# A change to a kernel

A Trainium2 kernel in Tile. Each change is traced through the code before it is run; then its result is given, and at the end why.

## The inputs

From the reference program:

~~~python
D_MODEL = 1024
BATCH = 1
SEQ = 256
DEPTH = 2
GRID_W = 64
CTX_LEN = 256
HEAD_DIM = 64
N_HEADS_TOTAL = D_MODEL // HEAD_DIM
A_HEADS = N_HEADS_TOTAL // 2
A_KV_HEADS = A_HEADS // 4
A_REP = A_HEADS // A_KV_HEADS
B_HEADS = N_HEADS_TOTAL // 4
C_HEADS = N_HEADS_TOTAL // 4
DIFF_DIM = HEAD_DIM // 2
WIN_H_MAX = 8
WIN_W = 16
Q_BLOCK = 128
FFN_DIM = ((8 * D_MODEL // 3 + 127) // 128) * 128
ROPE_THETA = 10000.0
EPS = 1e-6
IN_SIZES = (A_HEADS * HEAD_DIM, A_KV_HEADS * HEAD_DIM, A_KV_HEADS * HEAD_DIM,
            B_HEADS * HEAD_DIM, B_HEADS * HEAD_DIM, B_HEADS * HEAD_DIM,
            C_HEADS * HEAD_DIM, C_HEADS * HEAD_DIM, C_HEADS * HEAD_DIM)
IN_COLS = A_HEADS * HEAD_DIM + 2 * A_KV_HEADS * HEAD_DIM + 3 * B_HEADS * HEAD_DIM + 3 * C_HEADS * HEAD_DIM
N_META = 16
BLOCK = 128
N_PAD = BLOCK - N_META
FOX_HEADS = 8
FOX_HEAD_DIM = D_MODEL // 16
FOX_WIDTH = FOX_HEADS * FOX_HEAD_DIM
GLA_HEADS = 4
GLA_WIDTH = D_MODEL // 2
GLA_DK = GLA_DV // 2
def setup_inputs(seed=0):
    out = dict(first_inputs(seed))
    for name, value in second_inputs(seed + 1).items():
        if name != "x":
            out[name + "_2"] = value
    return out
def setup_inputs(seed=0):
    import zlib
    import numpy as np
    out = dict(_drawn_inputs(seed))
    spreads = {}
    factors = {'g_norm1': 8.0,
     'gq_a': 8.0,
     'gk_a': 8.0,
     'gq_b': 8.0,
     'gk_b': 8.0,
     'rpb_b': 8.0,
     'gq_c': 8.0,
     'gk_c': 8.0,
     'lambda_q1': 6.446,
     'lambda_k1': 5.477,
     'lambda_q2': 5.983,
     'lambda_k2': 3.208,
     'g_subln': 22.815,
     'g_norm2': 5.505,
     'conv_b': 5.971,
     'g_gla_out_2': 95.966,
     'g_post_ffn1_2': 24.032,
     'g_pre_ffn2_2': 22.549,
     'g_post_ffn2_2': 45.577,
     'w_alpha_up_2': 4.149,
     'b_alpha_2': 8.0,
     'b_f_2': 64.0,
     'g_pre_ffn1_2': 8.0,
     'g_pre_mix_2': 8.0,
     'g_post_mix_2': 26.657}
    for name, (base, spread) in spreads.items():
        noise = np.random.default_rng([zlib.crc32(name.encode()), seed]).standard_normal(out[name].shape)
        drawn = base * np.exp(spread * noise) if base else spread * noise
        out[name] = __import__('jax').numpy.asarray(drawn.astype(out[name].dtype))
    for name, factor in factors.items():
        out[name] = (out[name] * factor).astype(out[name].dtype)
    return out
~~~

## The kernel

This version passes the check below. Parts that the changes do not touch are left out, as marked.

~~~python
import math
from contextlib import ExitStack
import numpy as np
import concourse.bass as bass
import concourse.tile as tile
from concourse import mybir
F32 = mybir.dt.float32
F32R = mybir.dt.float32r
U8 = mybir.dt.uint8
AF = mybir.ActivationFunctionType
ALU = mybir.AluOpType
AX = mybir.AxisListType
P = 128
EPS = 1e-6
MASKED = -1.0e30
KC = 8
MM = 5
KD = 22
TX, TC, TM = 256, 256, 16
TH = TM + TX
_VEC = [
    ("b_ada", 48), ("g_norm1", 8), ("g_norm2", 8), ("conv_w0", 44), ("conv_w1", 44), ("conv_w2", 44),
    ("conv_b", 44), ("gq_a", 1), ("gk_a", 1), ("gq_b", 1), ("gk_b", 1), ("gq_c", 1), ("gk_c", 1),
    ("g_subln", 1), ("b_alpha", 2), ("b_f", 1), ("g_gla", 4), ("g_pre1", 8), ("g_post1", 8),
    ("g_prem", 8), ("g_postm", 8), ("g_pre2", 8), ("g_post2", 8),
]
_VOFF = {}
_n = 0
for _k, _w in _VEC:
    _VOFF[_k] = (_n, _w)
    _n += _w
NVEC = _n
_CON = [("ident", 128), ("ones", 128), ("ones128", 128), ("bd64", 128), ("bd32", 128), ("causal", 128)]
_COFF = {}
_n = 0
for _k, _w in _CON:
    _COFF[_k] = (_n, _w)
    _n += _w
NCON = _n
_CON1 = [("ca", 256), ("sa", 256), ("cc", 256), ("sc", 256), ("winmask", 64), ("rev", 128)]
_COFF1 = {}
_n = 0
for _k, _w in _CON1:
    _COFF1[_k] = (_n, _w)
    _n += _w
NCON1 = _n
IN1 = ("kc", "vc", "qc", "kc", "vc", "qc", "kb", "vb", "qb", "kb", "vb", "qb", "ka", "va", "qa", "qa", "qa", "qa")
LEVELS = (64, 32, 16, 8, 4, 2, 1)
def _constants():
    c, c1 = np.zeros((P, NCON), np.float32), np.zeros((P, NCON1), np.float32)
    def put(name, a):
        d, (o, w) = (c, _COFF[name]) if name in _COFF else (c1, _COFF1[name])
        d[:, o:o + w] = a
    i = np.arange(P)
    put("ident", np.eye(P))
    put("ones", np.full((P, P), 1.0 / 1024))
    put("ones128", np.full((P, P), 1.0 / 128))
    put("bd64", (i[:, None] // 64 == i[None, :] // 64) / 64.0)
    put("bd32", (i[:, None] // 32 == i[None, :] // 32) / 32.0)
    t = np.arange(TX)
    row, col = (t // 64).astype(np.float32), (t % 64).astype(np.float32)
    for nm, dim in (("a", 64), ("c", 32)):
        half = dim // 2
        inv = (np.float32(10000.0) ** (-np.arange(0, half, 2, dtype=np.float32) / np.float32(half))).astype(np.float32)
        ang = np.concatenate([row[:, None] * inv, col[:, None] * inv], -1).astype(np.float32)
        d = i % dim
        put("c" + nm, np.cos(ang).T[d // 2])
        put("s" + nm, np.sin(ang).T[d // 2] * np.where(d % 2 == 0, -1.0, 1.0)[:, None])
    qc = 63 - (i % 64)
    st = np.clip(qc - 8, 0, 48)
    kc = np.arange(64)
    put("winmask", np.where((kc[None] >= st[:, None]) & (kc[None] < st[:, None] + 16), 0.0, MASKED))
    put("causal", np.where(i[None, :] <= i[:, None], 0.0, MASKED))
    m = np.zeros((P, 8, P), np.float32)
    m[:, 0] = np.eye(P)
    s, q = i[:, None], i[None, :]
    for n, h in enumerate(LEVELS):
        m[:, n + 1] = (s // (2 * h) == q // (2 * h)) & (s // h % 2 == 0) & (q // h % 2 == 1)
    rev = np.zeros((P, P), np.float32)
    rev[i, (i // 64) * 64 + 63 - i % 64] = 1.0
    put("rev", rev)
    return c, c1, m.reshape(P, 8 * P)
def prep(v):
    f = lambda a: np.ascontiguousarray(a)
    d = {}
    def fm(a):
        n = a.shape[0]
        return a.reshape(n, KC, P).transpose(2, 1, 0)
# ... lines 89 to 94 left out
    d["w_ada"] = f(v["w_ada"])
    def tiles(w):
        l, k, m = w.shape
        return f(w.reshape(l, k // P, P, m // P, P).transpose(0, 3, 2, 1, 4).reshape(l, m // P, P, k))
    qa = np.concatenate([np.arange(64) + 64 * h for j in range(4) for h in (j, 4 + j)])
    w_in = v["w_in"]
    o = 512
    wk = {"ka": w_in[:, :, o:o + 128], "va": w_in[:, :, o + 128:o + 256]}
    o = 768
    for n in ("qb", "kb", "vb", "qc", "kc", "vc"):
        wk[n] = w_in[:, :, o:o + 256]
        o += 256
    wk["qa"] = w_in[:, :, :512][:, :, qa]
    parts = []
    for i, n in enumerate(IN1):
        j = IN1[:i].count(n)
        parts.append(wk[n][:, :, j * P:(j + 1) * P])
    d["w1_in"] = tiles(np.concatenate(parts, -1))
    d["w1_out"] = tiles(np.concatenate([v["w_out"][:, :512][:, qa], v["w_out"][:, 512:]], 1))
    d["w1_up"] = tiles(v["w_up"])
    d["w1_dn"] = tiles(v["w_down"])
    w = v["w_in_2"]
    c0 = np.cumsum([0, 512, 512, 512, 8, 256, 256, 512, 16, 512, 1024, 1024])
# ... lines 118 to 120 left out
    small[:, :, 32:48] = ga
    d["w2_in"] = tiles(np.concatenate([small, gq, gk, gv, fk, fv, fq, gr, ma, mb], -1))
    d["w2_fg"] = tiles(np.concatenate([v["w_fox_o_2"], v["w_gla_o_2"]], 1))
    d["w2_out"] = tiles(v["w_out_2"])
    for n in ("1", "2"):
        d["w2_up" + n] = tiles(v[f"w_ffn{n}_gu_2"])
        d["w2_dn" + n] = tiles(v[f"w_ffn{n}_down_2"])
    wal = np.zeros((2, 32, 256), np.float32)
    wal[:, :16] = v["w_alpha_up_2"]
    d["walpha"] = wal
    vec = np.zeros((2, P, NVEC), np.float32)
    def put(name, a):
        off, n = _VOFF[name]
        vec[:, :, off:off + n] = a.reshape(2, n, P).transpose(0, 2, 1)
# ... lines 135 to 142 left out
    for n in ("gq_c", "gk_c"):
        put(n, np.concatenate([v[n]] * 4, -1))
    put("g_subln", np.concatenate([v["g_subln"]] * 2, -1))
    put("b_alpha", v["b_alpha_2"])
    put("b_f", np.concatenate([v["b_f_2"], np.zeros((2, 120), np.float32)], -1))
# ... lines 148 to 151 left out
    d["vec"] = f(vec.transpose(1, 0, 2).reshape(P, 2 * NVEC))
    d["lamv"] = f(np.stack([v["lambda_q1"], v["lambda_k1"], v["lambda_q2"], v["lambda_k2"]], 1).reshape(1, 256))
    rp = np.zeros((2, 15, 4, 128), np.float32)
    rp[:, :, :, 48:79] = v["rpb_b"].transpose(0, 2, 1, 3)
# ... lines 156 to 158 left out
class Kern:
    def __init__(self, tc, ctx, A, out, dbg=None):
        self.tc, self.nc, self.A, self.out, self.dbg = tc, tc.nc, A, out, dbg or {}
        self.ctx = ctx
        self.pc = self.pool(ctx, "const", 1)
# ... lines 164 to 173 left out
    def pool(self, ctx, name, bufs, **k):
        return ctx.enter_context(self.tc.tile_pool(name=name, bufs=bufs, **k))
    def n(self, dt=F32, cols=512):
        return self.pool_n.tile([P, cols], dt, tag="n", name="n_t")
    def q(self, dt=F32, cols=2 * TH):
        return self.pool_q.tile([P, cols], dt, tag="q", name="q_t")
    def t(self, dt=F32, cols=544):
        return self.pool_t.tile([P, cols], dt, tag="t", name="t_t")
    def s(self, cols, dt=F32):
        return self.pool_s.tile([P, cols], dt, tag="s", name="s_t")
    def mmp(self):
        return self.ps_mm.tile([P, 512], F32, tag="mm", name="mm_t")
    def atp(self):
        return self.ps_at.tile([P, 512], F32, tag="at", name="at_t")
    def dump(self, name, ap):
        if name in self.dbg:
            self.nc.gpsimd.dma_start(self.dbg[name], ap)
    def vec(self, l, name, i=0, n=1):
        o, _ = _VOFF[name]
        o += l * NVEC + i
        return self.VEC[:, o:o + n]
    def con(self, name):
        if name in _COFF:
            o, w = _COFF[name]
            return self.CON[:, o:o + w]
        o, w = _COFF1[name]
        return self.CON1[:, o:o + w]
    def table(self, name):
        return self.tc.keep_in_program_order(self.nc.scalar.preload_act_table_set(name)).ins
    def table_exp(self):
        return self.table("natural_log_exp_and_others")
    def table_silu(self):
        return self.table("silu_and_others")
    def table_sigmoid(self):
        return self.table("sigmoid_and_others")
    def weight(self, ap):
        nc, k = self.nc, ap.shape[-1]
        raw = self.pool_w.tile([P, KC * P], F32, tag="raw", name="raw_t")
        hi = self.pool_w.tile([P, KC * P], F32R, tag="hi", name="hi_t")
        lo = self.pool_w.tile([P, KC * P], F32R, tag="lo", name="lo_t")
        nc.sync.dma_start(raw[:, :k], ap)
        nc.scalar.activation(hi[:, :k], raw[:, :k], AF.Copy)
        nc.vector.tensor_tensor(lo[:, :k], raw[:, :k], hi[:, :k].bitcast(F32), ALU.subtract)
        return hi, lo
    def mm1(self, ps, w, k, x, start, stop):
        (hi, lo), (xh, xl) = w, x
        wh, wl = hi[:, k * P:(k + 1) * P], lo[:, k * P:(k + 1) * P]
        self.nc.tensor.matmul(ps, wh, xh, start=start, stop=False)
        self.nc.tensor.matmul(ps, wh, xl, start=False, stop=False)
        self.last_mm = self.nc.tensor.matmul(ps, wl, xh, start=False, stop=stop).ins
    def mm(self, ps, w, xs, first=True, last=True, order=None):
        order = order or range(len(xs))
        for i, k in enumerate(order):
            self.mm1(ps, w, k, xs[k], first and i == 0, last and i == len(xs) - 1)
    def gemm(self, tiles, done, head=3, hook=None, order=None, fill=None, ws=None):
        order = order or range(KC)
        ws = ws or [self.weight(t[0]) for t in tiles[:head]]
        pss = [self.mmp()[:, :t[2]] for t in tiles[:head]]
        for i, k in enumerate(order):
            for w, ps, t in zip(ws, pss, tiles):
                self.mm1(ps, w, k, t[1][k], i == 0, i == KC - 1)
        if hook:
            hook()
        for i, ps in enumerate(pss):
            done(i, ps)
        for i, t in list(enumerate(tiles))[head:]:
            if i == head and self.behind:
                with self.tc.issue_after(self.behind[0]), self.tc.issue_after(self.behind[1]):
                    w = self.weight(t[0])
                self.behind = None
            else:
                w = self.weight(t[0])
            ps = self.mmp()[:, :t[2]]
            self.mm(ps, w, t[1], order=order)
            done(i, ps)
            if fill:
                fill()
    def split(self, src, hi, lo):
        self.nc.scalar.activation(hi, src, AF.Copy)
        self.nc.vector.tensor_tensor(lo, src, hi.bitcast(F32), ALU.subtract)
    def rsq(self, ms, n, first=None, then=None):
        nc = self.nc
# ... lines 256 to 259 left out
        nc.scalar.activation(l, y, AF.Square)
        if first is not None:
            nc.vector.tensor_tensor(first, first, y, ALU.mult)
        nc.vector.scalar_tensor_tensor(l, ms, EPS, l, ALU.add, ALU.mult)
        if first is not None:
            nc.vector.scalar_tensor_tensor(first, l, -3.0, first, ALU.add, ALU.mult)
            then()
# ... lines 267 to 270 left out
    def stat_new(self, n, eng=None):
        st = self.Stat()
        st.n, st.c, st.acc, st.eng = n, 0, None, eng or self.nc.gpsimd
        return st
    def stat_add(self, st, src, scale=1.0):
        nc, n = self.nc, st.n
        sq = self.t()[:, :n]
        nc.scalar.activation(sq, src, AF.Square, scale=scale)
        if st.c == 0:
            st.acc = sq
        elif st.c < KC - 1:
            st.eng.tensor_tensor(st.acc, st.acc, sq, ALU.add)
        else:
            st.last = sq
        st.c += 1
    def stat_end(self, st, *first):
        ms = self.atp()[:, :st.n]
        self.nc.tensor.matmul(ms, self.con("ones"), st.acc, start=True, stop=False)
        self.nc.tensor.matmul(ms, self.con("ones"), st.last, start=False, stop=True)
        return self.rsq(ms, st.n, *first)
    def evac(self, out, ps):
        self.flip ^= 1
        if self.flip:
            self.nc.scalar.activation(out, ps, AF.Copy)
        else:
            self.nc.vector.tensor_copy(out, ps)
    def ada(self):
        nc = self.nc
        for l, v in ((l, v) for l in range(2) for v in range(6)):
            ps = self.atp()[:, :256]
            for k in range(KC):
                w = self.pool_w.tile([P, KC * P], F32, tag="raw", name="raw_t")
                nc.sync.dma_start(w, self.A["w_ada"][l, k * P:(k + 1) * P, v * 1024:(v + 1) * 1024])
                wv = w.rearrange("p (b g j) -> p g b j", b=8, g=4)
                for g in range(4):
                    self.last_ada = nc.tensor.matmul(ps[32 * g:32 * g + 32], self.CS[:, k, :], wv[:, g], start=k == 0,
                                                     stop=k == KC - 1).ins
                if k < KC - 1:
                    yield
            e, tr = self.t()[:, :256], self.t()[:, :256]
            nc.scalar.activation(e, ps, AF.Copy)
            nc.vector.transpose(tr, e)
            o, _ = _VOFF["b_ada"]
            o += l * NVEC + v * KC
            nc.vector.tensor_tensor(self.MOD[l][:, v * KC:(v + 1) * KC], tr.rearrange("p (b i) -> p b i", i=32)[:, :, 0:2],
                                    self.VEC[:, o:o + KC].unsqueeze(2).to_broadcast([P, KC, 2]), ALU.add)
            if v == 1:
                self.G1[l] = self.mod_gain(l, 1, "g_norm1")
            elif v == 4:
                self.G2[l] = self.mod_gain(l, 4, "g_norm2")
            self.known = 6 * l + v
            yield
    def ada_step(self, l, v):
        if self.known < 6 * l + v:
            next(self.mods)
    def ada_upto(self, l, v):
        while self.known < 6 * l + v:
            next(self.mods)
    def fill(self, l):
        if next(self.project, None) is None:
            self.ada_step(l, 4)
    def mod(self, l, v, c, part):
        return self.MOD[l][:, v * KC + c, part:part + 1]
    def mod_gain(self, l, v, name):
        nc = self.nc
        g = self.s(KC)
        a = self.p1.tile([P, KC, 2], F32, name=f"gain_{name}_{l}")
        nc.vector.tensor_scalar(g, self.vec(l, name, 0, KC), -0.5, None, ALU.mult)
        nc.vector.scalar_tensor_tensor(a, self.MOD[l][:, v * KC:(v + 1) * KC], 1.0,
                                       g.unsqueeze(2).to_broadcast([P, KC, 2]), ALU.add, ALU.mult)
        return a
    def modulate(self, l, v, gain, streams, zs, n, xn=None):
        nc = self.nc
        xs = []
        for c in range(KC):
            hi, lo = self.n(F32R), self.n(F32R)
            if xn:
                t = self.t()[:, :512]
                for part, _ in streams:
                    u = slice(part * 256, (part + 1) * 256)
                    g, sh = gain[:, c, part:part + 1], self.mod(l, v, c, part)
                    nc.scalar.activation(hi[:, u], xn[c][:, u], AF.Identity, scale=g, bias=sh)
                    nc.vector.tensor_scalar(t[:, u], xn[c][:, u], g, sh, ALU.mult, ALU.add)
                nc.vector.tensor_tensor(lo, t, hi.bitcast(F32), ALU.subtract)
                xs.append((hi, lo))
                continue
            for part, src in streams:
                t = self.t()[:, :256]
                nc.vector.scalar_tensor_tensor(t, src[c], gain[:, c, part:part + 1], zs[part], ALU.mult, ALU.mult)
                sh = self.mod(l, v, c, part)
                h = hi[:, part * 256:(part + 1) * 256]
                nc.scalar.activation(h, t, AF.Identity, bias=sh)
                nc.vector.scalar_tensor_tensor(lo[:, part * 256:(part + 1) * 256], t, sh, h.bitcast(F32), ALU.add, ALU.subtract)
            xs.append((hi[:, :n], lo[:, :n]))
        return xs
    def qk(self, ps, n, gain, bd, rope):
# ... lines 367 to 370 left out
        ms = self.atp()[:, :n]
        nc.tensor.matmul(ms, self.con(bd), sq, start=True, stop=True)
        z = self.rsq(ms, n)
        nc.vector.tensor_tensor(o[:, :n], o[:, :n], z, ALU.mult)
# ... lines 375 to 381 left out
    def values(self, ps, n=512):
        nc = self.nc
        e = self.t()[:, :n]
        nc.scalar.activation(e, ps, AF.Copy)
        tp = self.atp()
        for i in range(n // P):
            nc.tensor.transpose(tp[:, i * P:(i + 1) * P], e[:, i * P:(i + 1) * P], self.con("ident"))
        o = self.q()
        self.evac(o[:, :n], tp[:, :n])
        return o
    def soft(self, sp, nseg, nk):
        nc = self.nc
        pm = self.t()
        m, sm = self.s(nseg), self.s(nseg)
        nc.vector.tensor_reduce(m, sp.rearrange("p (s k) -> p s k", s=nseg), AX.X, ALU.max, negate=True)
        for i in range(nseg):
            nc.scalar.activation(pm[:, i * nk:(i + 1) * nk], sp[:, i * nk:(i + 1) * nk], AF.Exp, bias=m[:, i:i + 1],
                                 accum_out=sm[:, i:i + 1])
        return pm, sm
    def weigh(self, sps, nseg, nk, lam):
        nc = self.nc
        pm, sm = self.soft(sps[0], nseg, nk)
        nc.vector.reciprocal(sm, sm)
        for i in range(nseg):
            u = slice(i * nk, (i + 1) * nk)
            nc.scalar.activation(pm[:, u], pm[:, u], AF.Copy, scale=sm[:, i:i + 1])
        if len(sps) == 2:
            pm1, sm1 = self.soft(sps[1], nseg, nk)
            nc.vector.reciprocal(sm1, sm1)
            nc.vector.tensor_scalar(sm1, sm1, lam, None, ALU.mult)
            for i in range(nseg):
                u = slice(i * nk, (i + 1) * nk)
                nc.vector.scalar_tensor_tensor(pm[:, u], pm1[:, u], sm1[:, i:i + 1], pm[:, u], ALU.mult, ALU.add)
        return pm
    def stack(self, o, n, keys):
        nc = self.nc
        st = [self.q(F32R)[:, :n] for _ in range(2)]
        kl = [self.q(F32R)[:, :n] for _ in range(2)] if keys else None
        for hh in range(2):
            r, x = slice(64 * hh, 64 * hh + 64), slice(64 - 64 * hh, 128 - 64 * hh)
            nc.scalar.activation(st[hh][r], o[r, :n], AF.Copy)
            if keys:
                nc.scalar.activation(st[hh][x], o[r, :n], AF.Copy)
            nc.vector.tensor_tensor(kl[hh][r] if keys else st[hh][x], o[r, :n], st[hh][r].bitcast(F32), ALU.subtract)
            if keys:
                nc.scalar.activation(kl[hh][x], kl[hh][r].bitcast(F32), AF.Copy)
        return (st, kl) if keys else st
    def attend(self, l, kind, q, k, v, with_ctx, bias=None, lam=None):
        nc = self.nc
        ident = self.con("ident")
        pts = []
        def scores(sp, hh, i, qs, ks, last):
            if kind == "c":
                p0 = 64 * hh + 32 * i
                nc.tensor.matmul(sp, q[p0:p0 + 32, qs], k[p0:p0 + 32, ks], start=True, stop=last)
                return
            st, kl = k
            nc.tensor.matmul(sp, q[hh][:, qs], st[hh][:, ks], start=True, stop=False)
            nc.tensor.matmul(sp, q[hh][:, qs], kl[hh][:, ks], start=False, stop=last)
        for hh in range(2):
            maps = range(2 if kind == "c" else 1)
            px = [self.n().rearrange("p (k t) -> p k t", k=2) for _ in range(2)]
            for qi in range(2):
                sps = []
                for i in maps:
                    sp = self.mmp()
                    scores(sp, hh, i, slice(qi * P, (qi + 1) * P), slice(0, 512), bias is None)
                    if bias is not None:
                        for rr in range(2):
                            nc.tensor.matmul(sp[:, rr * P:(rr + 1) * P], self.con("rev"), bias(qi, rr, hh), start=False,
                                             stop=rr == 1)
                    sps.append(sp)
                pm = self.weigh(sps, 1, 512, lam)
                self.fill(l)
                tp = self.atp()
                for kc in range(4):
                    nc.tensor.transpose(tp[:, kc * P:(kc + 1) * P], pm[:, kc * P:(kc + 1) * P], ident)
                tv = tp.rearrange("p (k t) -> p k t", k=4)
                for i in range(2):
                    nc.vector.tensor_copy(px[i][:, :, qi * P:(qi + 1) * P], tv[:, 2 * i:2 * i + 2])
            pcx = None
            if with_ctx:
                sps = []
                for i in maps:
                    sp = self.mmp()
                    for qi in range(2):
                        scores(sp[:, qi * 256:(qi + 1) * 256], hh, i, slice(256 + qi * P, 256 + (qi + 1) * P),
                               slice(256, 512), True)
                    sps.append(sp)
                pm = self.weigh(sps, 2, 256, lam)
                self.fill(l)
                tp = self.atp()
                for kc in range(2):
                    for qi in range(2):
                        nc.tensor.transpose(tp[:, kc * 256 + qi * P:kc * 256 + (qi + 1) * P],
                                            pm[:, qi * 256 + kc * P:qi * 256 + (kc + 1) * P], ident)
                pcx = self.n()
                nc.vector.tensor_copy(pcx, tp)
            pts.append((px, pcx))
        po = self.atp()
        for kc in range(4):
            for hh, (px, pcx) in enumerate(pts):
                r0 = 64 * hh
                vv = v[:, kc * P + r0:kc * P + r0 + 64]
                nc.tensor.matmul(po[r0:r0 + 64, :256], vv, px[kc // 2][:, kc % 2], start=kc == 0,
                                 stop=kc == 3 and not with_ctx)
        if with_ctx:
            for kc in range(2):
                for hh, (px, pcx) in enumerate(pts):
                    r0 = 64 * hh
                    vv = v[:, (2 + kc) * P + r0:(2 + kc) * P + r0 + 64]
                    nc.tensor.matmul(po[r0:r0 + 64, 256:512], vv, pcx[:, kc * 256:(kc + 1) * 256], start=False, stop=kc == 1)
        return po[:, :512 if with_ctx else 256]
    def subln(self, po, n, gain):
        nc = self.nc
        sq, o = self.t()[:, :n], self.t()[:, :n]
        nc.scalar.activation(sq, po, AF.Square)
        nc.scalar.activation(o, po, AF.Copy, scale=gain)
        ms = self.atp()[:, :n]
        nc.tensor.matmul(ms, self.con("bd64"), sq, start=True, stop=True)
        z = self.rsq(ms, n)
        nc.vector.tensor_tensor(o, o, z, ALU.mult)
        return o
    def parts(self, src):
        n = src.shape[-1]
        hi, lo = self.n(F32R), self.n(F32R)
        self.split(src, hi[:, :n], lo[:, :n])
        return hi[:, :n], lo[:, :n]
    def first_layer(self, l):
        nc, A = self.nc, self.A
        wc = l == 0
        li = 0.8 - 0.6 * math.exp(-0.3 * l)
        nq = 512 if wc else 256
        X = [self.H[:, c, TM:TH] for c in range(KC)]
        C = [self.C[:, c, :] for c in range(KC)]
        both = ((0, X), (1, C))
        zs, head = None, self.head
        if not wc:
            head = [self.weight(A["w1_in"][l, j]) for j in range(3)]
            zs = [self.stat_end(s) for s in self.st]
            for _ in range(6):
                self.ada_step(l, 4)
        xs = self.modulate(l, 0, self.G1[l], both, zs, 512, self.xn if wc else None)
        cut = {n: [(h[:, :n], o[:, :n]) for h, o in xs] for n in (256, 512)}
        gains = {}
        for nm, sc in (("gq_a", 0.125), ("gk_a", 1.0), ("gq_b", 0.125), ("gk_b", 1.0), ("gq_c", 32 ** -0.5),
                       ("gk_c", 1.0), ("g_subln", 1.0 - li)):
            g = self.p1.tile([P, 1], F32, name=f"{nm}_{l}")
            nc.vector.tensor_scalar(g, self.vec(l, nm), -0.5 * sc, None, ALU.mult)
            gains[nm] = g
        lv = self.LAM[:, l * 128:(l + 1) * 128].rearrange("p (a b d) -> p a b d", a=2, b=2)
        pr, sm = self.t()[:, :64], self.s(2)
        nc.vector.tensor_tensor(pr.rearrange("p (a d) -> p a d", a=2), lv[:, :, 0], lv[:, :, 1], ALU.mult)
        nc.vector.tensor_reduce(sm, pr.rearrange("p (a d) -> p a d", a=2), AX.X, ALU.add)
        nc.scalar.activation(sm, sm, AF.Exp)
        lam = self.p1.tile([P, 1], F32, name=f"lam_{l}")
        nc.vector.tensor_tensor(lam, sm[:, 1:2], sm[:, 0:1], ALU.subtract)
        nc.vector.tensor_scalar(lam, lam, -li, None, ALU.add)
        T = {nm: [] for nm in IN1}
        def done(i, ps):
            nm = IN1[i]
            if nm[0] == "v":
                T[nm].append(self.values(ps))
            else:
                kd = nm[1]
                T[nm].append(self.qk(ps, ps.shape[-1], gains[f"g{nm[0]}_{kd}"], "bd32" if kd == "c" else "bd64",
                                     None if kd == "b" else kd))
        ns = [nq if nm[0] == "q" else 512 for nm in IN1]
        tiles = [(A["w1_in"][l, i], cut[n], n) for i, n in enumerate(ns)]
        self.gemm(tiles[:6], done, ws=head)
        def project():
            for i in range(6, len(tiles)):
                w, xx, n = tiles[i]
                w = self.weight(w)
                ps = self.mmp()[:, :n]
                self.mm(ps, w, xx)
                done(i, ps)
                yield True
        self.project = project()
        def get(nm, j):
            while len(T[nm]) <= j:
                next(self.project)
            return T[nm][j]
        hb = {}
        for qi in range(2):
            for rr in range(2):
                b = self.n()
                for rl in range(2):
                    r = 2 * qi + rl
                    src = bass.AP(A["rpb"].tensor, (l * 15 + 2 * rr - r + 7) * 512, [[1, 64], [128, 8], [1, 64]])
                    self.tc.keep_in_program_order(
                        nc.gpsimd.dma_start(b[64 * rl:64 * rl + 64, :].rearrange("p (x c) -> p x c", c=64), src))
                bv = b.rearrange("p (x c) -> p x c", c=64)
                nc.gpsimd.tensor_tensor(bv, bv, self.con("winmask").unsqueeze(1).to_broadcast([P, 8, 64]), ALU.add)
                hb[qi, rr] = b.rearrange("p (r h c) -> p r h c", r=2, h=4)
        O = [None] * 8
        order = []
        for j in range(2):
            po = self.attend(l, "c", get("qc", j), get("kc", j), get("vc", j), wc, lam=lam)
            O[6 + j] = self.parts(self.subln(po, nq, gains["g_subln"]))
            order.append(6 + j)
        for j in range(2):
            O[4 + j] = self.parts(self.attend(l, "b", self.stack(get("qb", j), nq, False), self.stack(get("kb", j), 512, True),
                                              get("vb", j), wc, bias=lambda qi, rr, hh, j=j: hb[qi, rr][:, :, 2 * j + hh, :]))
            order.append(4 + j)
        ka = self.stack(get("ka", 0), 512, True)
        for j in range(4):
            O[j] = self.parts(self.attend(l, "a", self.stack(get("qa", j), nq, False), ka, get("va", 0), wc))
            order.append(j)
        for _ in self.project:
            pass
        self.ada_upto(l, 4)
        st2 = [self.stat_new(256) for _ in range(2)]
        streams = both if wc else both[:1]
        def done(m, ps):
            for part, src in streams:
                nc.vector.scalar_tensor_tensor(src[m], ps[:, part * 256:(part + 1) * 256], self.mod(l, 2, m, part), src[m],
                                               ALU.mult, ALU.add)
                self.stat_add(st2[part], src[m])
        self.gemm([(A["w1_out"][l, m], O, nq) for m in range(KC)], done, order=order)
        self.dump(f"xm{l}", self.H[:, :, TM:TH])
        jj = [j + KD * h for j in range(KD) for h in range(2)]
        head = [self.weight(A["w1_up"][l, j]) for j in jj[:3]]
        zs = {part: self.stat_end(st2[part]) for part, _ in streams}
        for _ in range(6):
            self.ada_step(l, 5)
        xs = self.modulate(l, 3, self.G2[l], streams, zs, nq)
        self.table_silu()
        seg = lambda a: a.rearrange("p (s t) -> p s t", t=256)
        hid, raws = [], []
        def conv(jj, ps):
            u = self.t()[:, :nq]
            nc.scalar.activation(u, ps, AF.Identity, scale=self.vec(l, "conv_w1", jj), bias=self.vec(l, "conv_b", jj))
            uv, pv = seg(u), seg(ps)
            nc.vector.scalar_tensor_tensor(uv[:, :, 1:], pv[:, :, :255], self.vec(l, "conv_w0", jj), uv[:, :, 1:],
                                           ALU.mult, ALU.add)
            nc.vector.scalar_tensor_tensor(uv[:, :, :255], pv[:, :, 1:], self.vec(l, "conv_w2", jj), uv[:, :, :255],
                                           ALU.mult, ALU.add)
            return u
        def hidden(i, ps):
            j = i // 2
            raws.append(conv(j + KD * (i % 2), ps))
            if i % 2 == 0:
                return
            g, u = raws.pop(), raws.pop()
            nc.scalar.activation(g, g, AF.Silu)
            nc.gpsimd.tensor_tensor(u, u, g, ALU.mult)
            hid.append(self.hid(j, u, nq))
            if j == 7:
                self.ada_upto(l, 5)
            if wc and j in (8, 15):
                down((j - 8, j) if j == 8 else (8, 15), j)
        def down(rng, upto):
            a, b = rng
            last = b == KD
            for m in range(KC):
                ps = self.mmp()[:, :nq]
                cuts = [(a, b)] if wc else [(0, 8), (8, 15), (15, 22)]
                for x, y in cuts:
                    w = self.weight(A["w1_dn"][l, m][:, x * P:y * P])
                    self.mm(ps, w, hid[x:y], first=x == a, last=y == b)
                for part, src in streams:
                    nc.vector.scalar_tensor_tensor(src[m], ps[:, part * 256:(part + 1) * 256], self.mod(l, 5, m, part),
                                                   src[m], ALU.mult, ALU.add)
                    if last and wc:
                        self.stat_add(self.st[part], src[m])
                if last and not wc:
                    self.pre_chunk(m)
        self.st = [self.stat_new(256) for _ in range(2)]
        if not wc:
            self.pre_new(self.vec(0, "g_pre1", 0, KC))
        self.gemm([(A["w1_up"][l, j], xs, nq) for j in jj], hidden, fill=lambda: self.ada_step(*((1, 1) if wc else (1, 5))), ws=head)
        self.table_exp()
        down((15, KD) if wc else (0, KD), KD)
        self.dump(f"x{l}", self.H[:, :, TM:TH])
    def hid(self, j, u, n):
        if n > TH:
            hi, lo = self.q(F32R)[:, :n], self.q(F32R)[:, :n]
        elif j < 18:
            t = self.q(F32R)
            hi, lo = t[:, :n], t[:, TH:TH + n]
        else:
            hi, lo = self.n(F32R)[:, :n], self.n(F32R)[:, :n]
        self.split(u, hi, lo)
        return hi, lo
    def start(self):
        nc, A = self.nc, self.A
        pc = self.pc
        self.CON = pc.tile([P, NCON], F32, name="CON")
        self.VEC = pc.tile([P, 2 * NVEC], F32, name="VEC")
        self.H = pc.tile([P, KC, TH], F32, name="H")
        self.eps = pc.tile([P, 1], F32, name="eps")
        nc.vector.memset(self.eps, EPS)
    def first(self, ctx):
        nc, A = self.nc, self.A
        p1 = self.p1 = self.pool(ctx, "first", 1)
        self.CON1 = p1.tile([P, NCON1], F32, name="CON1")
        self.LAM = p1.tile([P, 256], F32, name="LAM")
        self.C = p1.tile([P, KC, TC], F32, name="C")
        self.MOD = [p1.tile([P, 48, 2], F32, name=f"MOD{l}") for l in range(2)]
        self.CS = p1.tile([P, KC, 32], F32, name="CS")
        cs = self.t()[:, :KC * 32]
        nc.sync.dma_start(cs, A["ccT"].rearrange("p c i -> p (c i)"))
        nc.sync.dma_start(self.H, A["hT"])
        nc.sync.dma_start(self.C, A["cT"])
        nc.sync.dma_start(self.CON, A["con"])
        nc.sync.dma_start(self.VEC, A["vec"])
        nc.scalar.activation(self.CS.rearrange("p c i -> p (c i)"), cs, AF.Silu)
        self.table_exp()
# ... lines 691 to 696 left out
        for i in range(16):
            next(self.mods)
            if i == 7:
                with self.tc.issue_after(self.last_ada):
# ... lines 701 to 705 left out
        self.head = [self.weight(A["w1_in"][0, j]) for j in range(3)]
        nc.sync.dma_start(self.CON1, A["con1"])
        nc.sync.dma_start(self.LAM, bass.AP(A["lamv"].tensor, 0, [[0, P], [1, 256]]))
        self.first_layer(0)
        self.first_layer(1)
    def pre_new(self, gain):
        self.xs, self.gain, self.pst = [], gain, self.stat_new(TH)
    def pre_chunk(self, c):
        nc = self.nc
        hi, lo = self.n(F32R, TH), self.n(F32R, TH)
        g = self.gain[:, c:c + 1]
        x = self.H[:, c, :]
        ins = nc.scalar.activation(hi, x, AF.Copy, scale=g).ins
        nc.vector.scalar_tensor_tensor(lo, x, g, hi.bitcast(F32), ALU.mult, ALU.subtract)
        self.stat_add(self.pst, x)
        self.xs.append((hi, lo))
        return ins
    def post(self, c0, ygs, stat, gain):
        nc = self.nc
        if gain is not None:
            self.pre_new(gain)
        xs = [self.H[:, m, c0:] for m in range(KC)]
        def then():
            nc.vector.tensor_tensor(xs[0], xs[0], ygs[0], ALU.add)
            if gain is not None:
                self.pre_chunk(0)
        z = self.stat_end(stat, ygs[0], then)
        for m in range(KC):
            if m:
                eng = nc.gpsimd if gain is None and m in (1, 4) else nc.vector
                eng.tensor_tensor(ygs[m], ygs[m], z, ALU.mult)
                add = eng.tensor_tensor(xs[m], xs[m], ygs[m], ALU.add)
                if gain is not None:
                    hi = self.pre_chunk(m)
                if gain is not None and m == 3:
                    self.behind = hi, add.ins
            if gain is None:
                nc.sync.dma_start(self.out[:, m, :], self.H[:, m, TM:])
    def ffn2(self, l, which, c0, gain):
        nc, A = self.nc, self.A
# ... lines 746 to 748 left out
        def hook():
            z.append(self.stat_end(self.pst)[:, c0:])
            self.table_silu()
        def done(i, ps):
            u = self.t()[:, :n]
            nc.vector.tensor_tensor(u, ps, z[0], ALU.mult)
            pend.append(u)
            if i % 2 == 0:
                return
            u, g = pend.pop(), pend.pop()
            nc.scalar.activation(g, g, AF.Silu, scale=-0.5)
            nc.gpsimd.tensor_tensor(u, u, g, ALU.mult)
            hid.append(self.hid(i // 2, u, n))
# ... lines 762 to 768 left out
        for m in range(KC):
            ps = self.mmp()[:, :n]
            for a, b in ((0, 8), (8, 15), (15, 22)):
                w = self.weight(A[f"w2_dn{which}"][l, m][:, a * P:b * P])
                self.mm(ps, w, hid[a:b], first=a == 0, last=b == KD)
            yg = self.n()[:, :n]
            self.stat_add(st, ps, scale=0.5)
            nc.scalar.activation(yg, ps, AF.Copy, scale=gp[:, m:m + 1])
            ygs.append(yg)
        self.post(c0, ygs, st, gain)
    def logsig(self, out, src, bias, np_=P, n=TH):
        nc = self.nc
        e = self.t()[:np_, :n]
        nc.scalar.activation(e, src, AF.Abs, bias=bias)
        nc.scalar.activation(e, e, AF.Exp, scale=-1.0)
        nc.scalar.activation(e, e, AF.Ln, bias=1.0)
        nc.vector.tensor_scalar(out, src, bias, 0.0, ALU.add, ALU.min)
        nc.vector.tensor_tensor(out, out, e, ALU.subtract)
    def mixer(self, l, c0, gain):
# ... lines 788 to 793 left out
        def pair():
            t = self.q()
            return [t[:, :TH], t[:, TH:2 * TH]]
        small, cb = self.q(), pair()
        gq, gk = pair(), pair()
        gv = self.p2.tile([P, 3, 512], F32, name=f"gv_{l}", tag="gv")
        fv = self.p2.tile([P, 3, 512], F32, name=f"fv_{l}", tag="fv")
        rb = self.p2.tile([P, 8, 144], F32, name=f"rb_{l}", tag="rb")
        fk, fq = [self.n(F32, TH) for _ in range(4)], [self.n(F32, TH) for _ in range(4)]
        b1, b2, b0 = [], [], []
        def put(out, ps, scale, a):
            nc.vector.scalar_tensor_tensor(out[:, a:], ps, -0.5 * scale, z[0][:, a:], ALU.mult, ALU.mult)
        def vals(dst, j, ps):
            e = self.t()[:, :TH]
            put(e, ps, 1.0, 0)
            tp = self.atp()
            nc.tensor.transpose(tp[:TM, 0:P], e[:, :TM], ident)
            for i in range(2):
                nc.tensor.transpose(tp[:, P * (i + 1):P * (i + 2)], e[:, TM + i * P:TM + (i + 1) * P], ident)
            nc.scalar.activation(dst[:TM, 0, j * P:(j + 1) * P], tp[:TM, 0:P], AF.Copy)
            nc.vector.tensor_copy(dst[:, 1:3, j * P:(j + 1) * P], tp[:, P:3 * P].rearrange("p (i f) -> p i f", i=2))
        def forget():
# ... lines 816 to 819 left out
            scr = self.pd.tile([8, TH], F32, name=f"cum_{l}")
# ... lines 821 to 836 left out
        def decay():
            for i in range(2):
                ps = self.atp()[:, :TH]
                nc.tensor.matmul(ps, self.WAL[32:64, l, i * P:(i + 1) * P], small[32:64, :TH], start=True, stop=True)
                la = self.t()[:, :TH]
                self.logsig(la, ps, self.vec(l, "b_alpha", i))
                for a, b in ((0, 16), (16, 144), (144, 272)):
                    nc.vector.tensor_tensor_scan(cb[i][:, a:b], self.ONE[:, a:b], la[:, a:b], 0.0, ALU.mult, ALU.add)
        def done(i, ps):
            if i == 0:
                put(small[:, :TH], ps, 1.0, 0)
            elif i < 3:
                put(gq[i - 1], ps, 0.125, 0)
            elif i < 5:
                put(gk[i - 3], ps, 1.0, 0)
            elif i < 9:
                vals(gv, i - 5, ps)
            elif i < 13:
                put(fk[i - 9], ps, 1.0, 0)
            elif i < 17:
                vals(fv, i - 13, ps)
            else:
                put(fq[i - 17], ps, 0.125, c0)
            if i == 4:
                decay()
            elif i == 6:
                forget()
        cols = [0] * 17 + [c0] * 4
        self.gemm([(A["w2_in"][l, i], cut[a], TH - a) for i, a in enumerate(cols)], done,
                  hook=lambda: z.append(self.stat_end(self.pst)))
        gates = {"gr": [], "ma": [], "mb": []}
        def gate():
            i = sum(map(len, gates.values()))
            nm = "gr" if i < 4 else "ma" if i < 12 else "mb"
            if i == 20:
                return
            if i % 2 == 0:
                spare.extend(pair())
            gates[nm].append(spare.pop(0))
            w = self.weight(A["w2_in"][l, 21 + i])
            ps = self.mmp()[:, :n]
            self.mm(ps, w, cut[c0])
            put(gates[nm][-1], ps, 1.0, c0)
        spare, og, of = [], [], []
        for i, _ in enumerate(self.gla(l, gq, gk, gv, cb, c0, og)):
            if i not in (3, 5, 7):
                gate()
# ... lines 884 to 891 left out
        with self.tc.issue_after(load):
            for j in range(4):
# ... lines 894 to 898 left out
                hi, lo = self.n(F32R, TH)[:, :n], self.n(F32R, TH)[:, :n]
                self.split(o, hi, lo)
                xg.append((hi, lo))
        def merge(m):
            with self.tc.issue_after(load):
                for nm in ("ma", "mb"):
                    g = gates[nm][m][:, c0:]
                    nc.scalar.activation(g, g, AF.Sigmoid)
        merge(0)
        ys = []
        for m in range(KC):
            if m + 1 < KC:
                merge(m + 1)
            hi, lo = ws[m] if m < 2 else self.weight(A["w2_fg"][l, m])
            y = []
            for i, (xx, nm) in enumerate(((of, "ma"), (xg, "mb"))):
                ps = self.mmp()[:, :n]
                self.mm(ps, (hi[:, i * 512:], lo[:, i * 512:]), xx)
# ... lines 917 to 920 left out
            hi, lo = self.n(F32R, TH)[:, :n], self.n(F32R, TH)[:, :n]
            self.split(y[0], hi, lo)
            ys.append((hi, lo))
        self.table_exp()
# ... lines 925 to 928 left out
        def done(m, ps):
            yg = self.n()[:, :n]
            self.stat_add(st, ps)
            nc.scalar.activation(yg, ps, AF.Copy, scale=gp[:, m:m + 1])
            ygs.append(yg)
        self.gemm([(A["w2_out"][l, m], ys, n) for m in range(KC)], done)
        self.post(c0, ygs, st, gain)
    def gla(self, l, gq, gk, gv, cb, c0, outs):
# ... lines 937 to 946 left out
        lm = self.LM
        for lev, h in enumerate((0,) + LEVELS):
            lo = 0 if h <= 8 and c0 == 0 else TM
            ws = []
            for i in range(2):
# ... lines 952 to 966 left out
            for c in range(2):
                for i in range(2):
                    kk, qq = ws[i]
                    a = TM + c * P
                    for r in range(2):
# ... lines 972 to 988 left out
        qs, ks, q2 = [], [], []
# ... lines 990 to 1110 left out
    def second(self, ctx):
        nc, A = self.nc, self.A
        p2 = self.p2 = self.pool(ctx, "second", 1)
        one = p2.tile([P, 1], F32, name="ONE")
        nc.vector.memset(one, 1.0)
        self.ONE = one.to_broadcast([P, TH])
        self.WAL = p2.tile([P, 2, 256], F32, name="WAL")
        nc.scalar.dma_start(self.WAL[32:64], A["walpha"].rearrange("l k m -> k l m"))
        self.LM = p2.tile([P, 8 * P], U8, name="LM")
# ... lines 1120 to 1131 left out
def build(tc, A, out, dbg=None):
    with ExitStack() as ctx:
        k = Kern(tc, ctx, A, out, dbg)
        k.start()
        with ExitStack() as c1:
            k.first(c1)
        with ExitStack() as c2:
            k.second(c2)
_INS = ["hT", "cT", "ccT", "w_ada", "w1_in", "w1_out", "w1_up", "w1_dn", "w2_in", "w2_fg", "w2_out", "w2_up1", "w2_dn1",
        "w2_up2", "w2_dn2", "walpha", "vec", "lamv", "rpb", "con", "con1", "lmask"]
def kernel(**inputs):
# ... lines 1143 to 1146 left out
    A = {}
    for name in _INS:
        a = arrays[name]
        A[name] = nc.dram_tensor(f"in_{name}_dram", a.shape, mybir.dt.from_np(a.dtype), kind="ExternalInput").ap()
    out = nc.dram_tensor("out_0_dram", (P, KC, TX), F32, kind="ExternalOutput").ap()
# ... lines 1152 to 1157 left out
~~~

## The check

Each version is built for the chip and then run in the instruction-level simulator with its race detector on. The run must end, and the outputs must be finite and agree with the reference within bounds. A version can fail by a data race, a semaphore race, a deadlock, NaN or inf, wrong values, a read of memory that it has not written, or a refusal by the build. The simulator fills memory that was never written with NaN and refuses most reads of bytes that still belong to an earlier tile. Tile gives a tile its slot at its first write; tiles of one tag take their slots in the order in which the code first writes them, while other ready work may be reordered; a deadlock over slots is found when the kernel is built.

## Change 1, to the kernel above

~~~diff
--- before.py
+++ after.py
@@ -44,7 +44,7 @@
     _COFF1[_k] = (_n, _w)
     _n += _w
 NCON1 = _n
-IN1 = ("kc", "vc", "qc", "kc", "vc", "qc", "kb", "vb", "qb", "kb", "vb", "qb", "ka", "va", "qa", "qa", "qa", "qa")
+IN1 = ("ka", "va", "qa", "qa", "qa", "qa", "kb", "vb", "qb", "kb", "vb", "qb", "kc", "vc", "qc", "kc", "vc", "qc")
 LEVELS = (64, 32, 16, 8, 4, 2, 1)
 def _constants():
     c, c1 = np.zeros((P, NCON), np.float32), np.zeros((P, NCON1), np.float32)
@@ -327,7 +327,7 @@
         while self.known < 6 * l + v:
             next(self.mods)
     def fill(self, l):
-        if next(self.project, None) is None:
+        if self.projected >= self.allowed or next(self.project, None) is None:
             self.ada_step(l, 4)
     def mod(self, l, v, c, part):
         return self.MOD[l][:, v * KC + c, part:part + 1]
@@ -426,14 +426,24 @@
             if keys:
                 nc.scalar.activation(kl[hh][x], kl[hh][r].bitcast(F32), AF.Copy)
         return (st, kl) if keys else st
+    def quarters(self, o, n, keys):
+        nc = self.nc
+        hi, lo = self.q(F32R)[:, :n], self.q(F32R)[:, :n]
+        self.split(o[:, :n], hi, lo)
+        res = []
+        for m in range(4):
+            t = self.q(F32R)[:, :n]
+            for b, src in enumerate((hi, lo, hi, lo) if keys else (hi, hi, lo, lo)):
+                nc.sync.dma_start(t[32 * b:32 * b + 32].bitcast(F32), src[32 * m:32 * m + 32].bitcast(F32))
+            res.append(t)
+        return res
     def attend(self, l, kind, q, k, v, with_ctx, bias=None, lam=None):
         nc = self.nc
         ident = self.con("ident")
         pts = []
         def scores(sp, hh, i, qs, ks, last):
             if kind == "c":
-                p0 = 64 * hh + 32 * i
-                nc.tensor.matmul(sp, q[p0:p0 + 32, qs], k[p0:p0 + 32, ks], start=True, stop=last)
+                nc.tensor.matmul(sp, q[2 * hh + i][:, qs], k[2 * hh + i][:, ks], start=True, stop=last)
                 return
             st, kl = k
             nc.tensor.matmul(sp, q[hh][:, qs], st[hh][:, ks], start=True, stop=False)
@@ -556,8 +566,9 @@
                 ps = self.mmp()[:, :n]
                 self.mm(ps, w, xx)
                 done(i, ps)
+                self.projected = i + 1
                 yield True
-        self.project = project()
+        self.project, self.projected, self.allowed = project(), 6, 15
         def get(nm, j):
             while len(T[nm]) <= j:
                 next(self.project)
@@ -576,18 +587,20 @@
                 hb[qi, rr] = b.rearrange("p (r h c) -> p r h c", r=2, h=4)
         O = [None] * 8
         order = []
-        for j in range(2):
-            po = self.attend(l, "c", get("qc", j), get("kc", j), get("vc", j), wc, lam=lam)
-            O[6 + j] = self.parts(self.subln(po, nq, gains["g_subln"]))
-            order.append(6 + j)
+        ka = self.stack(get("ka", 0), 512, True)
+        for j in range(4):
+            O[j] = self.parts(self.attend(l, "a", self.stack(get("qa", j), nq, False), ka, get("va", 0), wc))
+            order.append(j)
         for j in range(2):
             O[4 + j] = self.parts(self.attend(l, "b", self.stack(get("qb", j), nq, False), self.stack(get("kb", j), 512, True),
                                               get("vb", j), wc, bias=lambda qi, rr, hh, j=j: hb[qi, rr][:, :, 2 * j + hh, :]))
             order.append(4 + j)
-        ka = self.stack(get("ka", 0), 512, True)
-        for j in range(4):
-            O[j] = self.parts(self.attend(l, "a", self.stack(get("qa", j), nq, False), ka, get("va", 0), wc))
-            order.append(j)
+        self.allowed = len(tiles)
+        for j in range(2):
+            kk, qq = self.quarters(get("kc", j), 512, True), self.quarters(get("qc", j), nq, False)
+            po = self.attend(l, "c", qq, kk, get("vc", j), wc, lam=lam)
+            O[6 + j] = self.parts(self.subln(po, nq, gains["g_subln"]))
+            order.append(6 + j)
         for _ in self.project:
             pass
         self.ada_upto(l, 4)
~~~

### Trace

**1. The hunks in order.**
- `IN1` is reordered: a first, then b, then c. It indexes `w1_in` in `prep`, `ns`, and the order of the `T` lists.
- `fill` gains the gate `self.projected >= self.allowed`.
- `quarters` is new: six `q` tiles per call, one split, sixteen DMAs on `nc.sync`.
- `scores` for kind "c" uses one 128-row product on tile `2 * hh + i`.
- `project` records `self.projected = i + 1`; the initial values are 6 and 15.
- The heads run a, b, c; `allowed` becomes 18 before c.

The pool sizes are set in left-out lines of `__init__`, and the head of `qk` is left out too.

**2. Does the weight packing follow `IN1`?** `prep` loops `for i, n in enumerate(IN1)` with `j = IN1[:i].count(n)`. New indices are ka 0, va 1, qa 2 to 5, kb/vb/qb 6 to 11, kc/vc/qc 12 to 17. `tiles` reads `A["w1_in"][l, i]` with the same i, and `done` takes `nm = IN1[i]`. `self.head` loads j = 0, 1, 2 of the same array, now ka, va, qa. In layer 1 qa has n = 256 and ka, va 512; `cut[n]` has both. The four qa chunks append to `T["qa"]` in j order. Closed by the shared tuple.

**3. The gate and `get`.** Are `self.projected` and `self.allowed` set before a read? `fill` is called only from `attend`, after `self.project, self.projected, self.allowed = project(), 6, 15`.
- Layer 0 has six fills per attend. a0 runs i = 6 to 11, and a1's first three run 12, 13, 14, giving projected = 15. Later fills go to `ada_step`.
- Layer 1 has four fills. a0 runs 6 to 9, a1 10 to 13, a2 14.
- The b heads find i = 6 to 11 present.
- c0 finds kc0, vc0, qc0 (12 to 14); its fills run 15, 16, 17, and c1 finds them. When the generator ends, `next(..., None)` gives None and ada goes on.

No generator re-enters itself, since `done` calls no `fill`.

**4. Is the c product right?** Keys are stacked `(hi, lo, hi, lo)` and queries `(hi, hi, lo, lo)`, in blocks of 32. The 128-row contraction gives qh·kh + qh·kl + ql·kh + ql·kl, the full product of the two splits. Tile m holds source rows 32m to 32m+31; the removed line had `p0 = 64 * hh + 32 * i`, so m = 2hh + i agrees. The four b values fill rows 0 to 127, so no row is left unwritten. Columns: keys 512, queries nq. Layer 0 reads queries up to 512; layer 1 has no context and reads 0 to 255.

**5. Operand legality.** `split` writes F32R with ScalarE and VectorE from SBUF. The DMAs have `bitcast(F32)` on both sides. The Trainium skill's DMA page says an F32R destination always casts and that a cast is SWDGE only; with both sides F32 it is a plain copy, legal on the sync queue. Each moves 32 partitions from dim 0, with unit-step rows of 1 or 2 KiB, and names each destination once. The rows then feed an F32R matmul with bits that `split` already rounded. Would the builder object that the writing DMA carries F32? The Trainium skill does not say, so this stays a residual risk.

**6. PSUM in c.** With context, two single matmuls write columns 0:256 and 256:512 of one bank, each `start=True, stop=True`. The second clears bits, not data (the skill's PSUM page), and nothing accumulates later there. Dropping the 32-row row tiles also removes neighbouring row groups on the PE.

**7. Do the `q` slots suffice?** Layer 1's `hid` puts j < 18 into one `q` tile each, and `down` reads them only after all 44 up tiles, so the passing code holds 18 at once. The pool therefore has at least 18. Taking each `qk` result as one `q` tile (its allocation is left out):
- After a0: va, qa1 to qa3, `ka` stack 4, six projected.
- In a1 at i = 14: va 1, qa2 and qa3 2, `ka` stack 4, qa1 stack 2, nine projected: 18. `st[0]` has had its last read by that third fill, so 17 suffice.
- a2: 1 + 1 + 4 + 2 + 9 = 17 once qa2 is stacked; 18 just before.
- b0: nine plus 6 = 15.
- c0: vc0 and twelve tiles of two `quarters` calls, at most 13 or so; then 9, plus three projections, is 12.
- c1: its twelve come as c0's nine go.

Within 18 throughout.

**8. Do the `n` slots suffice?** `xs` holds 16 until projection 17, now in c0 instead of earlier; `hb` holds 4 until b1. In layer 0 an attend holds px 2+2 and pcx 1+1, all until `po`.
- a3: 16 + 4 + 6 (O) + 6 = 32.
- b0: 16 + 4 + 8 + 6 = 34.
- b1: `hb[0, *]` falls free after the hh = 1, qi = 0 scores and the rest before pcx, so 33 is its peak.
- c0: 16 + 12 + 2 = 30 before the last projection frees `xs`.

The old order held about 28 (layer 1, b0: 16 + 4 + 4 + 4). In `mixer`, `xg` 8 and up to 14 of `ys` are in `n`, and `of` may add 8. So the printed lines count 34 in code order, and usage of 28 to 30 before. The buffer count itself is in the left-out `__init__`; a pool too small could give a slot cycle at build, since `xs` is freed only by later projections. This cannot be closed either way.

**9. Remaining order.** `order` now runs 0 to 7, each `O[j]` set before `gemm(..., order=order)`; `mm` starts on i = 0. `self.ada_upto(l, 4)` still follows. The hi and lo tiles of `quarters` are freed only after their DMAs, which Tile orders with semaphores, and `quarters` runs no loop over slots it must itself free: 6 then 6 fit. `hb` is still written before any head.

**10. Weighing.** Packing, indexing, numerics, PSUM and `q` slots close. The riskiest new demand is the `n` pool, counted at 34 in code order in layer 0's b0, followed by DMA-written F32R operands; neither is shown to fail by a printed line. The riskiest new access, the DMA into `t[32 * b:32 * b + 32]`, closes on the four-block loop and the F32 bitcast. The forecast is a narrow pass, with a slot deadlock the main alternative.

Verdict before the run: it passes the check (chance of passing: 54 in 100).

### Result

The version passed the check. It also gave the right result on a Trainium2 chip.

## Why change 1 passed

A near version deadlocked:

~~~text
DeadlockException: Deadlock detected!
Tile q_t_1481 (needed by I-1483, InstActivation from kernel.py::370) is waiting for a slot of tag 'q' of pool 'heads' (bufs=18); all of that tag's slots are held by q_t_1014, q_t_1069, q_t_1156, q_t_1229, q_t_1284, q_t_1353, q_t_1426, q_t_510, q_t_613, q_t_663, q_t_697, q_t_698, q_t_699, q_t_700, q_t_759, q_t_827, q_t_882, q_t_946.
Tile raw_t_1908 (needed by I-1909, InstDMACopy from kernel.py::303) is waiting for a slot of tag 'raw' of pool 'weights' (bufs=4); all of that tag's slots are held by raw_t_1771, raw_t_1796, raw_t_1819, raw_t_1846.
[cut]
~~~

From that version to this one:

~~~diff
--- before.py
+++ after.py
@@ -328,5 +328,5 @@
             next(self.mods)
     def fill(self, l):
-        if next(self.project, None) is None:
+        if self.projected >= self.allowed or next(self.project, None) is None:
             self.ada_step(l, 4)
     def mod(self, l, v, c, part):
@@ -567,6 +567,7 @@
                 self.mm(ps, w, xx)
                 done(i, ps)
+                self.projected = i + 1
                 yield True
-        self.project = project()
+        self.project, self.projected, self.allowed = project(), 6, 15
         def get(nm, j):
             while len(T[nm]) <= j:
@@ -595,4 +596,5 @@
                                               get("vb", j), wc, bias=lambda qi, rr, hh, j=j: hb[qi, rr][:, :, 2 * j + hh, :]))
             order.append(4 + j)
+        self.allowed = len(tiles)
         for j in range(2):
             kk, qq = self.quarters(get("kc", j), 512, True), self.quarters(get("qc", j), nq, False)
~~~

The `q` pool is the tight place: the message prints `bufs=18` for tag `q`. The rule, in the message, is that a tile waits until a slot of its tag is free.

In the near version `fill` projects whenever a chunk is left. In layer 0 each a head calls it six times, so a0 runs i = 6 to 11 and a1 runs 12 to 17. At a1's last call the slots hold `va`, qa2 and qa3 (3), the `ka` stack (4, likely `q_t_697` to `q_t_700`) and chunks 6 to 16 (11): 18. Chunk 17, likely `q_t_1481`, needs a nineteenth. None can free: qa2 and qa3 wait for later heads, `va` and the `ka` stack for a3, the rest for b and c. The `raw` wait likely follows from this.

Here `self.projected >= self.allowed` with 15 stops after chunk 14. In a1 that leaves 3 + 4 + 9 = 16, plus qa1's two stack tiles, whose first has had its last read: 17. Stacking qa2 touches 16 + 2 = 18, then qa2 frees. `self.allowed = len(tiles)` comes after the b heads, when the a and b tiles are spent, so c0 projects 15 to 17 into free slots.

The trace in hindsight. Step 7 decided it: its `q` counts of 18, 17 and 15 recount, and the message's `bufs=18` confirms the bound it drew from `hid`. It did not run the ungated fills, where layer 0 needs 19. One remark in step 3 is false, without effect on the verdict: after chunk 17 `self.projected` is 18 and equals `self.allowed`, so the gate itself sends `fill` to `ada_step`, and the `None` from `next` is never reached there. Step 8's counts of 34 in b0 and 33 in b1 also recount in code order; its pool size sat in the left-out `__init__`, and its mixer figures rest partly on left-out lines. The pass settles that the `n` pool suffices, and that the builder takes the F32R operands that `quarters` writes here by DMAs from one SBUF tile to another with F32 bitcasts, the doubt of step 5. The chip run gave the right result too. Step 7 took each `qk` result as one `q` tile although its allocation is left out; the message's eleven single tiles after the `ka` stack fit that.

To carry over. When projections are reordered or run ahead to fill gaps, count the tiles of the shared tag that stay live until later heads, at each fill call and at each stack, against the tag's slots, and check that any cap on the run-ahead is lifted only after those tiles are spent.
